# A change to a kernel

A Trainium2 kernel in Tile. Each change is traced through the code before it is run; then its result is given, and at the end why.

## The inputs

From the reference program:

~~~python
D_MODEL = 1024
BATCH = 1
SEQ = 128
DEPTH = 2
DEC_BATCH = 1
DEC_SEQ = 256
PAST_LEN = 128
GRID_W = 64
NA_HEADS = 8
NA_DH = 64
NA_ROWS = 8
NA_COLS = 16
NA_QCOL_BLOCK = 16
NA_KCOL_BLOCK = 32
DIFF_HEADS = 4
DIFF_DH = 64
RET_HEADS = 8
RET_DH = 64
RET_CHUNK = 128
LRU_WIDTH = 512
LRU_BLOCKS = 8
LRU_CONV = 4
LRU_C = 8.0
N_BRANCH = 4
BRANCH_W = 512
D_FF = 4 * D_MODEL
ROPE_BASE = 10000.0
QUERY_BLOCK = 128
EPS = 1e-6
NEG_INF = -1e30
NA_W = NA_HEADS * NA_DH
DIFF_QK_W = 2 * DIFF_HEADS * DIFF_DH
DIFF_V_W = DIFF_HEADS * 2 * DIFF_DH
RET_W = RET_HEADS * RET_DH
IN_WIDTHS = (NA_W, NA_W, NA_W, DIFF_QK_W, DIFF_QK_W, DIFF_V_W, RET_W, RET_W, RET_W, RET_W, LRU_WIDTH, LRU_WIDTH, N_BRANCH * D_MODEL)
IN_WIDTH = sum(IN_WIDTHS)
kernel_name = "hybrid_flow_backbone_ctx_prefix_step"
~~~

The reference program's inputs, by name, type and shape:

~~~text
x_prompt: float32 [1, 128, 1024]
x_sample: float32 [1, 256, 1024]
cache_na_k: float32 [1, 2, 8, 128, 64]
cache_na_v: float32 [1, 2, 8, 128, 64]
cache_diff_k: float32 [1, 2, 2, 4, 128, 64]
cache_diff_v: float32 [1, 2, 4, 128, 128]
state_ret_fwd: float32 [1, 2, 8, 64, 64]
state_ret_bwd: float32 [1, 2, 8, 64, 64]
state_lru_fwd: float32 [1, 2, 512]
state_lru_bwd: float32 [1, 2, 512]
c: float32 [1, 1024]
c_ctx: float32 [1024]
ada_w: float32 [2, 1024, 6144]
ada_b: float32 [2, 6144]
norm_mix_pre: float32 [2, 1024]
norm_mix_post: float32 [2, 1024]
norm_ffn_pre: float32 [2, 1024]
norm_ffn_post: float32 [2, 1024]
w_in: float32 [2, 1024, 10240]
na_rpb: float32 [2, 8, 15, 31]
diff_lq1: float32 [2, 64]
diff_lk1: float32 [2, 64]
diff_lq2: float32 [2, 64]
diff_lk2: float32 [2, 64]
diff_norm: float32 [2, 128]
ret_theta_fwd: float32 [2, 8]
ret_theta_bwd: float32 [2, 8]
ret_norm: float32 [2, 512]
lru_conv_w: float32 [2, 4, 512]
lru_conv_b: float32 [2, 512]
lru_wa_fwd: float32 [2, 8, 64, 64]
lru_ba_fwd: float32 [2, 512]
lru_wx_fwd: float32 [2, 8, 64, 64]
lru_bx_fwd: float32 [2, 512]
lru_lam_fwd: float32 [2, 512]
lru_wa_bwd: float32 [2, 8, 64, 64]
lru_ba_bwd: float32 [2, 512]
lru_wx_bwd: float32 [2, 8, 64, 64]
lru_bx_bwd: float32 [2, 512]
lru_lam_bwd: float32 [2, 512]
w_branch: float32 [2, 4, 512, 1024]
w_out: float32 [2, 1024, 1024]
mlp_w1: float32 [2, 1024, 4096]
mlp_w2: float32 [2, 4096, 1024]
~~~

## The kernel

This version passes the check below. Parts that the changes do not touch are left out, as marked.

~~~python
import math
from contextlib import ExitStack
import numpy as np
import concourse.bass as bass
import concourse.tile as tile
from concourse import mybir
from concourse._compat import with_exitstack
F32 = mybir.dt.float32
F32R = mybir.dt.float32r
AF = mybir.ActivationFunctionType
ALU = mybir.AluOpType
PSUM = bass.MemoryType.PSUM
DRAM = bass.MemoryType.DRAM
DEPTH = 2
D = 1024
KT = D // 128
NTOK = 384
EPS = 1e-6
GELU_C = math.sqrt(2.0 / math.pi)
C_ID, C_ROT, C_MASK, C_COS, C_SIN, C_REL, C_IO, C_ZF, C_ZB, C_END = (
    0, 128, 256, 320, 576, 832, 1216, 1472, 1473, 1474)
R_MIX, R_FFN, R_CB, R_CW, R_BAF, R_BXF, R_LF, R_BAB, R_BXB, R_LB, R_SF, R_SB, R_RN, R_DN, R_END = (
# ... lines 23 to 49 left out
class Clock:
    HOP = 0.08
    def __init__(self):
        self.eng = dict(PE=0.0, ACT=0.0, DVE=0.0, POOL=0.0, SP=0.0, DMA=0.0)
        self.ready, self.used, self.slots = {}, {}, {}
    def alloc(self, t, tag, bufs):
        live = self.slots.setdefault(tag, [])
        free = 0.0
        if len(live) >= bufs:
            old = min(live, key=lambda n: self.used[n])
            live.remove(old)
            free = self.used[old]
        live.append(t.name)
        self.ready[t.name] = self.used[t.name] = free
        return t
    def at(self, needs):
        return max((x if isinstance(x, float) else self.ready.get(x.name, 0.0) + self.HOP for x in needs), default=0.0)
    def free(self, tag, bufs, n):
        u = sorted(self.used[x] for x in self.slots.get(tag, []))
        u = [0.0] * (bufs - len(u)) + u
        return u[n - 1]
    def note(self, eng, cost, outs, ins, dma=0.0):
        s = self.eng[eng]
        for a in ins:
# ... lines 74 to 77 left out
        self.eng[eng] = e
# ... lines 79 to 86 left out
def _size(a):
    n = 1
    for s in a.shape[1:]:
        n *= s
    return n
class Engine:
    def __init__(self, clock, raw, key):
        self.clock, self.raw, self.key = clock, raw, key
    def __getattr__(self, name):
        f = getattr(self.raw, name)
        def call(*a, **k):
            r = f(*a, **k)
            aps = [x for x in (*a, *k.values()) if hasattr(x, "space")]
            outs = [aps[0]]
            if "accum_out" in k:
                outs.append(k["accum_out"])
            if name == "tensor_tensor_reduce":
                outs.append(aps[-1])
            self.clock.note(self.key, self.cost(name, aps, k), outs, aps[1:], self.moved(name, aps))
            return r
        return call
    def moved(self, name, aps):
        if name != "dma_start":
            return 0.0
        return _size(aps[0]) * aps[0].shape[0] * 4 / 330e3
    def cost(self, name, aps, k):
# ... lines 113 to 133 left out
        return 0.07 + n / 960
def run(gen):
    for _ in gen:
        pass
@with_exitstack
def hybrid_flow_kernel(ctx: ExitStack, tc: tile.TileContext, I, O):
    nc = tc.nc
    cp = ctx.enter_context(tc.tile_pool(name="cp", bufs=1))
    wp = ctx.enter_context(tc.tile_pool(name="wp", bufs=1))
    sp = ctx.enter_context(tc.tile_pool(name="sp", bufs=1))
    ps = ctx.enter_context(tc.tile_pool(name="ps", bufs=1, space=PSUM))
    dp = ctx.enter_context(tc.tile_pool(name="dp", bufs=1, space=DRAM))
    ctx.enter_context(tc.manual_schedule())
    clock = Clock()
    ACT, DVE, POOL = (Engine(clock, e, k) for e, k in ((nc.scalar, "ACT"), (nc.vector, "DVE"), (nc.gpsimd, "POOL")))
    PE, SP = Engine(clock, nc.tensor, "PE"), Engine(clock, nc.sync, "SP")
    act, dve, pool, mm = ACT.activation, DVE, POOL, PE.matmul
    BUFS = {"raw": 2, "wh": 3, "wl": 3}
    def wtile(shape, dt, tag):
        return clock.alloc(wp.tile(shape, dt, tag=tag, name=tag, bufs=BUFS[tag]), tag, BUFS[tag])
    def stile(shape, tag, bufs, dt=F32):
        return clock.alloc(sp.tile(shape, dt, tag=tag, name=tag, bufs=bufs), tag, bufs)
    def ctile(tag):
        return stile([128, 392], tag, 4)
    def tmp():
        return stile([128, 392], "tmp", 9)
    def half():
        return stile([128, 512], "half", 4)
    def big():
        return stile([128, 1024], "big", 4)
    def small(n, tag="small", bufs=24):
        return stile([128, n], tag, bufs)
    NB = dict(y=6, mm=2)
    def bank(tag="y"):
        return clock.alloc(ps.tile([128, 512], F32, tag=tag, name=tag, bufs=NB[tag]), tag, NB[tag])
    cst = cp.tile([128, C_END], F32, name="cst")
# ... lines 170 to 175 left out
    def transpose(out, in_, n=128):
        PE.transpose(out, in_, ident[0:n, 0:n])
    condT = cp.tile([128, KT, 32], F32, name="condT")
# ... lines 179 to 186 left out
    mhalf = cp.tile([128, 8], F32, name="mhalf")
    pool.memset(mhalf, -0.5)
    def rstd_(ss, n, width):
        v = small(n)
        dve.tensor_scalar(v, ss, 1.0 / width, EPS, op0=ALU.mult, op1=ALU.add)
        r = small(n)
        pool.tensor_tensor(r, v, mhalf[:, 0:n], op=ALU.pow)
        return r
    def x_src(l, t):
        if l == 0:
            return I["x_prompt"][0] if t == 0 else I["x_sample"][0, (t - 1) * 128:t * 128]
        return xscr[t * 128:(t + 1) * 128]
    xscr = dp.tile([NTOK, D], F32, name="xscr")
    def load_x(l):
        xs = []
        for t in range(3):
            x = big()
            SP.dma_start(x, x_src(l, t))
            xs.append(x)
        return xs
# ... lines 207 to 221 left out
    def turn_rows(r, pp):
        p = bank()
        transpose(p[:, 0:R_END], r, R_END)
        act(pp, p[:, 0:R_END], AF.Copy)
    def stage_params():
# ... lines 227 to 276 left out
        lp = cp.tile([128, 48], F32, name="lp")
# ... lines 278 to 289 left out
        for l in range(DEPTH):
            pp = pps[l]
            li = 0.8 - 0.6 * math.exp(-0.3 * l)
            nlam = cp.tile([128, 1], F32, name=f"nlam{l}")
            dve.tensor_sub(nlam, e2[:, 2 * l + 1:2 * l + 2], e2[:, 2 * l:2 * l + 1])
            dve.tensor_scalar(nlam, nlam, -li, None, op0=ALU.add)
            hb = cp.tile([128, 24], F32, name=f"hb{l}")
            dve.tensor_scalar(hb, pp[:, R_BAF:R_BAF + 24], 0.5, None, op0=ALU.mult)
            dn = cp.tile([128, 1], F32, name=f"dn{l}")
            dve.tensor_scalar(dn, pp[:, R_DN:R_DN + 1], 1.0 - li, None, op0=ALU.mult)
            rn = cp.tile([128, 4], F32, name=f"rn{l}")
            dve.tensor_scalar(rn, pp[:, R_RN:R_RN + 4], 0.5, None, op0=ALU.mult)
            lg = lp[:, 16 * l:16 * l + 16].rearrange("p (d h) -> p d h", d=2)
            lgc = cp.tile([128, 2, 4], F32, name=f"lgc{l}")
            dve.tensor_copy(lgc[0:64], lg[0:64, :, 0::2])
            dve.tensor_copy(lgc[64:128], lg[64:128, :, 1::2])
            nlb = cp.tile([128, 8], F32, name=f"nlb{l}")
            dve.tensor_scalar(nlb, lg[:, 1], -1.0, None, op0=ALU.mult)
            zt = cp.tile([128, 8, 2], F32, name=f"zt{l}")
            for d, col in enumerate((C_ZF, C_ZB)):
                dve.tensor_scalar(zt[:, :, d], lg[:, d], cst[:, col:col + 1], None, op0=ALU.mult)
            act(zt, zt, AF.Exp)
            LP[l].update(nlam=nlam, hb=hb, dn=dn, rn=rn, lg=lg, nlb=nlb, lgc=lgc, zt=zt,
                         kl=lp[:, 32 + 8 * l:40 + 8 * l].rearrange("p (d j) -> p d j", d=2))
            yield
    loads = []
    state = dict(load=0, split=0, held=0)
    LA = 2
    queue, active, stream = [], [], []
    LIMIT = (8, 4)
    BACKLOG = 2.0
    def add_load(src, view, pieces):
        ld = dict(src=src, view=view, pieces=[], raw=None, left=len(pieces))
        for sl, dims, fn, pre in pieces:
            ld["pieces"].append(dict(load=ld, sl=sl, dims=dims, fn=fn, pre=pre, op=None, whole=False, home=None))
        loads.append(ld)
    def issue_loads(n):
        while state["load"] < min(n, len(loads)):
            i = state["load"]
            if i >= BUFS["raw"] and loads[i - BUFS["raw"]]["left"]:
                break
            ld = loads[i]
            raw = wtile([128, 2048], F32, "raw")
            ld["raw"] = ld["view"](raw)
            SP.dma_start(ld["raw"], ld["src"])
            state["load"] += 1
    def split(hi, lo, s):
        t, n = clock.eng, _size(s)
        if t["DVE"] + n / 1920 + n / 960 < t["ACT"] + n / 1200:
            dve.tensor_copy(hi, s)
        else:
            act(hi, s, AF.Copy)
        dve.tensor_sub(lo, s, hi)
    def half_of(v, n):
        if isinstance(v, list):
            return v[n]
        return v[:, n] if len(v.shape) == 3 else v[:, n * 512:(n + 1) * 512]
    def home_bia():
        b = [stile([128, 640], "bia", 4, F32R)[:, 0:512] for _ in range(4)]
        return b[0:2], b[2:4]
    def home_sbd():
        return [[b[:, 0:512], b[:, 512:1024]] for b in (stile([128, 1024], "sbd", 1, F32R), stile([128, 1024], "big", 4, F32R))]
    def ahead(i):
        n = LA
        while i + 1 < len(stream) and (n or stream[i + 1]["home"]):
            i += 1
            n -= stream[i]["home"] is None
        return i
    def prepare(i):
        while state["split"] <= min(i, len(stream) - 1):
            p = stream[state["split"]]
            ld = p["load"]
            if ld["raw"] is None:
                issue_loads(state["load"] + 1)
                if ld["raw"] is None:
                    break
            if p["sl"] is None:
                p["op"] = (ld["raw"],)
            else:
                s = p["sl"](ld["raw"])
                if p["home"]:
                    hi, lo = p["home"]()
                    for n in range(2):
                        split(hi[n], lo[n], half_of(s, n))
                else:
                    hi = p["dims"](wtile([128, 1024], F32R, "wh"))
                    lo = p["dims"](wtile([128, 1024], F32R, "wl"))
                    split(hi, lo, s)
                p["op"] = (hi, lo)
                ld["left"] -= 1
            state["split"] += 1
        issue_loads(len(loads))
    def later(gen, tag, cap=(0, 0)):
        task = dict(gen=gen, tag=tag, cap=cap, need=())
        if cap == (0, 0):
            active.append(task)
        else:
            queue.append(task)
    def advance(task):
        r = next(task["gen"], "end")
        if r == "end":
            active.remove(task)
        else:
            task["need"] = r or ()
    def admit():
        while queue and all(sum(t["cap"][i] for t in active) + queue[0]["cap"][i] <= LIMIT[i] for i in range(2)):
            active.append(queue.pop(0))
    def poll():
        admit()
        for task in list(active):
            now = clock.eng["PE"]
            if max(clock.eng["DVE"], clock.eng["ACT"]) > now + BACKLOG or clock.free("y", 6, 2) > now or state["held"] > 4:
                return
            need = task["need"]
            if need() if callable(need) else clock.at(need) <= now:
                advance(task)
    def drain_side(tag):
        while any(t["tag"] == tag for t in queue + active):
            admit()
            for task in list(active):
                if not callable(task["need"]) or task["need"]():
                    advance(task)
    def run_stream():
        stream.extend(p for ld in loads for p in ld["pieces"])
        i = 0
        while i < len(stream):
            p = stream[i]
            prepare(ahead(i))
            if p["pre"]:
                p["pre"]()
            poll()
            if p["whole"]:
# ... lines 422 to 430 left out
            i += n
    def greedy(gens):
        todo = [[g, next(g)] for g in gens]
        while todo:
            c = min(todo, key=lambda c: clock.at(c[1]))
            r = next(c[0], "end")
            if r == "end":
                todo.remove(c)
            else:
                c[1] = r
    def hl_tiles():
        return (stile([128, KT, NTOK], "hh", 1, F32R), stile([128, KT, NTOK], "hl", 1, F32R))
    def halves(v):
        return v[:, 0:512], v[:, 512:1024]
    def sum_squares(parts):
        ss = small(2)
        for n in range(2):
            act(half(), parts[n], AF.Square, accum_out=ss[:, n:n + 1])
        return ss
    def rstd_row(ss):
        v, r = small(1), small(1)
        dve.tensor_add(v, ss[:, 0:1], ss[:, 1:2])
        dve.tensor_scalar(v, v, 1.0 / D, EPS, op0=ALU.mult, op1=ALU.add)
        pool.tensor_tensor(r, v, mhalf[:, 0:1], op=ALU.pow)
        return r
    def post_norm(x, t, y, G):
        yield y
        ss = sum_squares(y)
        yield (ss,)
        r = rstd_row(ss)
        q = min(t, 1)
        xs = halves(x)
        yield (r,)
        d = half()
        dve.scalar_tensor_tensor(d, y[0], r, G[q][0], op0=ALU.mult, op1=ALU.mult)
        dve.tensor_add(xs[0], xs[0], d)
        yield (r,)
        d = half()
        dve.scalar_tensor_tensor(d, y[1], r, G[q][1], op0=ALU.mult, op1=ALU.mult)
        dve.tensor_add(xs[1], xs[1], d)
# ... lines 471 to 484 left out
    def pre_norm_b(t, H, AB, ps_):
        q = min(t, 1)
        hh, hl = H
        dst = slice(t * 128, (t + 1) * 128)
        for n in range(2):
            p = ps_[n]
            yield (p,)
            A, B = AB
            hf = half()
            on_act = clock.eng["ACT"] < clock.eng["DVE"]
            for j in range(4):
                k = n * 4 + j
                s = slice(j * 128, (j + 1) * 128)
                if on_act:
                    act(hf[:, s], p[:, s], AF.Identity, scale=A[:, k, q:q + 1], bias=B[:, k, q:q + 1])
                else:
                    dve.tensor_scalar(hf[:, s], p[:, s], A[:, k, q:q + 1], B[:, k, q:q + 1], op0=ALU.mult, op1=ALU.add)
            hv = hf.rearrange("p (j c) -> p j c", j=4)
            yield (hf,)
            split(hh[:, n * 4:n * 4 + 4, dst], hl[:, n * 4:n * 4 + 4, dst], hv)
    def pre_norm(x, t, H, AB, tag):
        out = []
        yield from pre_norm_a(x, tag, out)
        yield from pre_norm_b(t, H, AB, out)
    def add_ada(l, g, done, now):
        st = {}
        def start():
            br, pr = half(), half() if g else None
            dve.memset(br, 0.0)
            if g:
                dve.memset(pr, 1.0)
            for q in range(2):
                ACT.dma_start(br[q::32], I["ada_b"][l, g * 2048:(g + 1) * 2048].rearrange("(g c) -> g c", g=4))
                if g:
                    gain = I["norm_mix_post" if g == 1 else "norm_ffn_post"][l].rearrange("(g c) -> g c", g=2)
                    r0 = 0 if g == 1 else 64
                    ACT.dma_start(pr[r0 + q:r0 + q + 33:32], gain)
            st["br"], st["pr"] = br, pr
        def piece(k):
            def fn(raw):
                yield
                if k == 0:
                    state["held"] += 1
                    st["acc"] = bank()
                if k == (0 if now else KT - 3):
                    start()
                for c in range(4):
                    mm(st["acc"][32 * c:32 * c + 32], condT[:, k], raw[:, c * 512:(c + 1) * 512],
                       start=k == 0, stop=k == KT - 1, tile_position=(0, 32 * c))
                if k == KT - 1:
                    R = stile([128, 512], "R", 2) if g else half()
                    dve.tensor_add(R, st["acc"], st["br"])
                    state["held"] -= 1
                    if g:
                        dve.tensor_mul(R, R, st["pr"])
                    def finish():
                        yield (R,)
                        p = bank()
                        for j in range(4):
                            transpose(p[:, j * 128:(j + 1) * 128], R[:, j * 128:(j + 1) * 128])
                        mod = stile([128, 4, 4, 2], "mod", 4)
                        pv = p.rearrange("p (j g q) -> p g j q", j=4, g=4)
                        for c in range(4):
                            dve.tensor_copy(mod[:, c], pv[:, c, :, 0:2])
                        done(R, mod)
                    if now:
                        run(finish())
                    else:
                        later(finish(), "ada")
            return fn
# ... lines 555 to 557 left out
    def scale_cols(mod, c0, pp, row):
        A = stile([128, KT, 2], "A", 2)
        sc = mod[:, c0:c0 + 2].rearrange("p g j q -> p (g j) q")
        for q in range(2):
            dve.scalar_tensor_tensor(A[:, :, q], sc[:, :, q], 1.0, pp[:, row:row + 8], op0=ALU.add, op1=ALU.mult)
        return A
    def gain_tiles(R, r0):
        G = []
        for q in range(2):
            g = []
            for n in range(2):
                t = stile([128, 512], "v", 6)
                s = R[r0 + 32 * n + q:r0 + 32 * n + q + 1, :]
                SP.dma_start(t, bass.AP(tensor=s.tensor, offset=s.offset, ap=[list(s.ap[0]), [0, 128], [1, 512]]))
                g.append(t)
            G.append(g)
        return G
    def triple(p, pairs):
        n = len(pairs)
        for i, (ah, al, bh, bl) in enumerate(pairs):
            mm(p, ah, bh, start=i == 0, stop=False)
            mm(p, ah, bl, start=False, stop=False)
            mm(p, al, bh, start=False, stop=i == n - 1)
            if i % 2:
                yield
    def add_proj_cm(l, c0, n, H, evac, pre=None):
        def piece(i):
            def fn(hi, lo):
                p = bank("mm")[:, 0:NTOK]
                hh, hl = H()
                yield from triple(p, [(hi[:, k], lo[:, k], hh[:, k], hl[:, k]) for k in range(KT)])
                evac(i, p)
            return fn
        for i in range(0, n, 2):
            src = I["w_in"][l][:, c0 + i * 128:c0 + i * 128 + 256].rearrange("(k p) c -> p k c", p=128)
            add_load(src, lambda raw: raw.rearrange("p (k c) -> p k c", k=KT),
                     [((lambda v, s=s: v[:, :, s * 128:(s + 1) * 128]),
                       (lambda t: t.rearrange("p (k c) -> p k c", k=KT)),
                       piece(i + s), pre if i + s == 0 else None) for s in range(2)])
    def add_proj_tm(l, c0, H, evac, first=False):
        st = {}
        def part(kq, t, hi, lo):
            hh, hl = H()
            if kq == 0:
                st[t] = bank()
                state["held"] += 1
            tk = slice(t * 128, (t + 1) * 128)
            p = st[t]
            for kk in range(2):
                k = kq * 2 + kk
                wh, wl = half_of(hi, kk), half_of(lo, kk)
                mm(p, hh[:, k, tk], wh, start=k == 0, stop=False)
                mm(p, hl[:, k, tk], wh, start=False, stop=False)
                mm(p, hh[:, k, tk], wl, start=False, stop=k == KT - 1)
            if kq == 3:
                evac(t, p)
                state["held"] -= 1
        def piece(kq):
            def fn(hi, lo):
                for t in range(3):
                    part(kq, t, hi, lo)
                    yield
            return fn
        for khalf in range(2):
            src = I["w_in"][l][khalf * 512:(khalf + 1) * 512, c0:c0 + 512].rearrange("(k p) c -> p k c", p=128)
            add_load(src, lambda raw: raw.rearrange("p (k c) -> p k c", k=4),
                     [((lambda v, s=s: v[:, 2 * s:2 * s + 2]), (lambda t: t.rearrange("p (k c) -> p k c", k=2)),
                       piece(khalf * 2 + s), None) for s in range(2)])
        loads[-1]["pieces"][1]["home"] = home_bia if first else None
        return part
    def add_layer(l):
        S = {}
        P = lambda k: LP[l][k]
        def vtile():
            return stile([128, 512], "v", 6)
        def heads(v, n):
            return v.rearrange("p (h d) -> p h d", h=n)
        def v_evac(name, out=None, n=8):
            S[name] = [None] * 3
            def ev(t, p):
                v = vtile()
                act(v, p, AF.Copy)
                S[name][t] = v
                if t == 0 and out is not None:
                    ACT.dma_start(out.rearrange("h t d -> t h d"), heads(v, n))
            return ev
        def load_ctx(kname, vname, comps):
            kr = half()
            if comps:
                ACT.dma_start(kr.rearrange("p (c h d) -> p c h d", c=2, h=4)[:, 0], I[kname][0, l, 0].rearrange("h t d -> t h d"))
                ACT.dma_start(kr.rearrange("p (c h d) -> p c h d", c=2, h=4)[:, 1], I[kname][0, l, 1].rearrange("h t d -> t h d"))
                vh = 4
            else:
                ACT.dma_start(heads(kr, 8), I[kname][0, l].rearrange("h t d -> t h d"))
                vh = 8
            vc = stile([128, 512], "vctx", 1)
            ACT.dma_start(heads(vc, vh), I[vname][0, l].rearrange("h t d -> t h d"))
            return kr, vc
        def ctx_task(key, kname, vname, comps):
            kr, vc = load_ctx(kname, vname, comps)
            yield (kr,)
            p = bank()
            for j in range(4):
                transpose(p[:, j * 128:(j + 1) * 128], kr[:, j * 128:(j + 1) * 128])
            kc = stile([128, 4, 128], "kctx", 1)
            act(kc, p.rearrange("p (j c) -> p j c", j=4), AF.Copy)
            S[key] = kc, vc
        def key_out(tiles, outs):
            yield tiles
            p = bank()
            for j in range(4):
                transpose(p[:, j * 128:(j + 1) * 128], tiles[j][:, 0:128])
            ko = half()
            act(ko, p, AF.Copy)
            n = 8 // len(outs)
            for i, o in enumerate(outs):
                ACT.dma_start(o, heads(ko[:, i * (512 // len(outs)):(i + 1) * (512 // len(outs))], n))
        def softmax_exp(sc, W):
            nm = small(1)
            dve.tensor_reduce(nm, sc, mybir.AxisListType.X, ALU.max, negate=True)
            e = tmp()[:, 0:W]
            sm = small(1)
            act(e, sc, AF.Exp, bias=nm, accum_out=sm)
            return e, sm
        def inverse(sm):
            r = small(1)
            dve.reciprocal(r, sm)
            return r
        S["dq"], S["dk"] = [None] * 4, [None] * 4
        def rope(x):
            p = bank()[:, 0:256]
            mm(p, rot, x[:, 128:384], start=True, stop=True)
            a = tmp()[:, 0:256]
            pool.tensor_tensor(a, x[:, 128:384], cst[:, C_COS:C_COS + 256], op=ALU.mult)
            b = tmp()[:, 0:256]
            dve.tensor_mul(b, p, cst[:, C_SIN:C_SIN + 256])
            dve.tensor_add(x[:, 128:384], a, b)
        def rope_task(x):
            yield (x,)
            rope(x)
        def dq_evac(i, p):
            t = ctile("setA_q")
            act(t[:, 0:NTOK], p, AF.Copy, scale=0.125)
            S["dq"][i] = t
            if i == 0:
                lru_load()
                later(ctx_task("dctx", "cache_diff_k", "cache_diff_v", True), "yB")
            later(rope_task(t), "yB")
        def dk_evac(i, p):
            t = ctile("setA_k")
            act(t[:, 0:NTOK], p, AF.Copy)
            S["dk"][i] = t
            later(rope_task(t), "yB")
            if i == 3:
                later(key_out(S["dk"], [O["df_k"][0, l, c].rearrange("h t d -> t h d") for c in range(2)]), "yB")
                for h in range(4):
                    later(diff_head(h), "yB", (4, 1))
                later(S["split_yB"](), "yB")
# ... lines 716 to 723 left out
            def combine(er):
                (e0, s0), (e1, s1) = er
                yield (s0, s1)
                r0, r1 = inverse(s0), inverse(s1)
                r1l = small(1)
                dve.tensor_mul(r1l, r1, P("nlam"))
                dve.tensor_scalar(e0, e0, r0, None, op0=ALU.mult)
                dve.scalar_tensor_tensor(e0, e1, r1l, e0, op0=ALU.mult, op1=ALU.add)
                return e0
            def sample(t):
                er = []
                for c in range(2):
                    s = bank()[:, 0:384]
                    lq = q[c][rs, 128 + 128 * t:256 + 128 * t]
                    mm(s[:, 0:256], lq, k[c][rs, 128:384], start=True, stop=True)
                    mm(s[:, 256:384], lq, S["dctx"][0][rs, js[c]], start=True, stop=True)
                    er.append(softmax_exp(s, 384))
                return (yield from combine(er))
            def put(a, t):
                p = bank()
                for b in range(3):
                    transpose(p[:, b * 128:(b + 1) * 128], a[:, b * 128:(b + 1) * 128])
                act(atv[:, :, t], p[:, 0:384].rearrange("p (b c) -> p b c", b=3), AF.Copy)
# ... lines 747 to 800 left out
        NL = 386
        def atile():
            return stile([128, 392], "acc", 8)
# ... lines 804 to 810 left out
            xd = ctile("setB_x")
# ... lines 812 to 816 left out
        def gelu(a, gv):
            yield (a,)
            dve.tensor_scalar(a, a, 0.044715, 1.0, op0=ALU.mult, op1=ALU.add)
            dve.tensor_mul(a, a, gv)
            yield (a,)
            act(a, a, AF.Tanh, scale=GELU_C)
            yield (a,)
            dve.scalar_tensor_tensor(gv, a, 1.0, gv, op0=ALU.add, op1=ALU.mult)
        def lg_evac(j, p):
            g = ctile("setB_g")
            gv = g[:, 0:NTOK]
            act(gv, p, AF.Copy)
            a = atile()[:, 0:NTOK]
            act(a, p, AF.Square)
            S["gg"][j] = g
            later(gelu(a, gv), "yB")
            later(lru_tile(j), "yD", (7, 0))
            if j == 3:
                later(S["split_yD"](), "yD")
        def lru_w(m):
            return S["bia"][m][:, 128:384].rearrange("p (j e) -> p j e", j=4)
        def lru_load():
            S["bia"] = [stile([128, 640], "bia", 4) for _ in range(4)]
            for b in S["bia"]:
                pool.memset(b[:, 0:128], 0.0)
                pool.memset(b[:, 512:640], 0.0)
            for m, n in enumerate(("lru_wa_fwd", "lru_wx_fwd", "lru_wa_bwd", "lru_wx_bwd")):
                ACT.dma_start(lru_w(m), I[n][l].rearrange("(j q) d e -> (q d) j e", q=2))
# ... lines 845 to 924 left out
        def rq_evac(j, p):
            if j == 0:
                later(ctx_task("nctx", "cache_na_k", "cache_na_v", False), "yA")
            t = ctile("setA_q")
            act(t[:, 0:NTOK], p, AF.Copy)
            S["rq"][j] = t
        def rk_evac(j, p):
            t = ctile("setA_k")
            act(t[:, 0:NTOK], p, AF.Copy, scale=0.125)
            S["rk"][j] = t
            later(ret_pair(j), "yC", (6, 2))
            if j == 3:
                later(S["split_yC"](), "yC")
# ... lines 938 to 1022 left out
        def backward(t):
            return t[:, 128:384].rearrange("p (r c) -> p r c", r=4)[:, :, ::-1]
        def nq_evac(i, p):
            t = ctile("setB_x")
            act(t[:, 0:128], p[:, 0:128], AF.Copy, scale=0.125)
            act(backward(t), p[:, 128:384].rearrange("p (r c) -> p r c", r=4), AF.Copy, scale=0.125)
            S["nq"][i] = t
            if i == 0:
                na_bias(0)
                na_bias(1)
        def nk_evac(i, p):
            t = ctile("setB_g")
            act(t[:, 0:NTOK], p, AF.Copy)
            S["nk"][i] = t
            later(na_pair(i), "yA", (6, 2))
            if i == 3:
                later(key_out(S["nk"], [O["na_k"][0, l].rearrange("h t d -> t h d")]), "yA")
                later(S["split_yA"](), "yA")
        def na_bias(j):
            rpb = I["na_rpb"]
            for hh in range(2):
                b = S["bia"][2 * (j % 2) + hh][:, 128:512]
                for par in range(2):
                    off = rpb.offset + ((l * 8 + 2 * j + hh) * 15 + 5 - par) * 31 - 48
                    ACT.dma_start(b[64 * par:64 * par + 64].rearrange("p (j c) -> p j c", j=6),
                                        bass.AP(tensor=rpb.tensor, offset=off, ap=[[1, 64], [31, 6], [1, 64]]))
# ... lines 1049 to 1075 left out
            def scaled(es):
                yield [s for _, s in es]
                for z, sm in es:
                    dve.tensor_scalar(z, z, inverse(sm), None, op0=ALU.mult)
                return [z for z, _ in es]
            def put(es, t):
                order = (0, 1, 2) if t == 0 else (2, 0, 1)
                for hh in range(2):
                    p = bank()
                    for c in range(3):
                        transpose(p[:, order[c] * 128:(order[c] + 1) * 128], es[hh][:, c * 128:(c + 1) * 128])
                    act(ptv[hh][:, :, t], p[:, 0:384].rearrange("p (b c) -> p b c", b=3), AF.Copy)
# ... lines 1088 to 1127 left out
        acc, th = {}, {}
        def gate_evac(i, p):
            t = stile([128, NTOK], "th", 4)
            act(t, p, AF.Tanh, scale=0.5)
            th[i] = t
        def split_m(d):
            mh, ml = S["M"]
            act(mh[:, d], acc[d], AF.Copy, scale=0.5)
            dve.scalar_tensor_tensor(ml[:, d], acc[d], 0.5, mh[:, d], op0=ALU.mult, op1=ALU.subtract)
        def add_gate_branch(bi, ykey, first, last):
            Y = {}
            def split_y(j):
                yh, yl = stile([128, NTOK], "yh", 4, F32R), stile([128, NTOK], "yl", 4, F32R)
                split(yh, yl, S[ykey][j])
                Y["h"].append(yh)
                Y["l"].append(yl)
            def split_task():
                Y["h"], Y["l"] = [], []
                yield lambda: S["yfree"]
                S["yfree"] = False
                for j in range(4):
                    yield lambda: S[ykey][j] is not None
                    split_y(j)
            def need_y():
                drain_side(ykey)
            def piece(dd):
                def fn(hi, lo):
                    for s in range(2):
                        d = 2 * dd + s
                        p = bank("mm")[:, 0:NTOK]
                        c = slice(s * 128, (s + 1) * 128)
                        yield from triple(p, [(hi[:, k, c], lo[:, k, c], Y["h"][k], Y["l"][k]) for k in range(4)])
                        if first:
                            acc[d] = atile()[:, 0:NTOK]
                            dve.scalar_tensor_tensor(acc[d], th[d], 1.0, p, op0=ALU.add, op1=ALU.mult)
                        else:
                            t = th[d]
                            dve.scalar_tensor_tensor(t, t, 1.0, p, op0=ALU.add, op1=ALU.mult)
                            (dve if last else pool).tensor_tensor(acc[d], acc[d], t, op=ALU.add)
                    if dd == 3:
                        S["yfree"] = True
                    if last and dd == 2:
                        S["M"] = hl_tiles()
                    if last and dd >= 2:
                        for d in range(4) if dd == 2 else range(4, 8):
                            split_m(d)
                return fn
# ... lines 1175 to 1181 left out
            S["split_" + ykey] = split_task
        def out_mm(k, t, hi, lo):
            mh, ml = S["M"]
            tk = slice(t * 128, (t + 1) * 128)
            for n in range(2):
                p, wh, wl = S["y"][t][n], half_of(hi, n), half_of(lo, n)
                mm(p, mh[:, k, tk], wh, start=k == 0, stop=False)
                mm(p, ml[:, k, tk], wh, start=False, stop=False)
                mm(p, mh[:, k, tk], wl, start=False, stop=k == KT - 1)
        def add_out():
            def piece(k):
                def fn(hi, lo):
                    if k == 0:
                        S["y"] = [[bank() for _ in range(2)] for _ in range(3)]
                    for t in range(3):
                        out_mm(k, t, hi, lo)
                        yield
                return fn
            def first():
                S["X"] = load_x(l)
                S["G"] = gain_tiles(G[(l, 1)][0], 0)
                S["A2"] = scale_cols(G[(l, 2)][1], 0, pps[l], R_FFN)
                S["B2"] = G[(l, 1)][1][:, 2:4].rearrange("p g j q -> p (g j) q")
            for k in range(0, KT, 2):
                src = I["w_out"][l][k * 128:(k + 2) * 128].rearrange("(k p) c -> p k c", p=128)
                add_load(src, lambda raw: raw.rearrange("p (k c) -> p k c", k=2),
                         [((lambda v, s=s: v[:, s]), (lambda t: t), piece(k + s), first if k + s == 0 else None)
                          for s in range(2)])
            tail = loads[-2]["pieces"][0]
            tail["home"], loads[-2]["pieces"][1]["home"] = home_bia, home_sbd
            tail["whole"], tail["fn"] = True, out_tail
        def out_tail(i):
            prepare(i + 4)
            ops = [stream[i + s]["op"] for s in range(4)]
            for t in range(3):
                for s in range(4):
                    out_mm(KT - 4 + s, t, *ops[s])
            S["H2"] = S["M"]
            up_p = [bank("mm") for _ in range(2)]
            end = clock.eng["PE"]
            def ups(tk):
                for s in range(2):
                    run(up_mm(up_p[s], tk, *stream[i + 4 + s]["op"]))
            def rows_(t):
                yield from post_norm(S["X"][t], t, S["y"][t], S["G"])
                yield from pre_norm(S["X"][t], t, S["H2"], (S["A2"], S["B2"]), "y")
                yield (S["H2"][1],)
                if t == 0:
                    ups(slice(0, 128))
            def more():
                yield (end,)
                prepare(i + 5)
            greedy([rows_(0), more(), rows_(1), rows_(2)])
            ups(slice(128, 384))
            for s in range(2):
                up_evac(s, up_p[s])
            S["G2"] = gain_tiles(G[(l, 2)][0], 64)
            S["z"] = [[bank() for _ in range(2)] for _ in range(3)]
            return 6
        s_ = {}
        def up_mm(p, tk, hi, lo):
            hh, hl = S["H2"]
            yield from triple(p[:, tk], [(hi[:, k], lo[:, k], hh[:, k, tk], hl[:, k, tk]) for k in range(KT)])
        def up_evac(f, p):
            p = p[:, 0:NTOK]
            r = tmp()[:, 0:NTOK]
            act(r, p, AF.Relu)
            dve.tensor_mul(r, r, p)
            sh = stile([128, NTOK], "yh", 4, F32R)
            sl = stile([128, NTOK], "yl", 4, F32R)
            act(sh, r, AF.Copy)
            dve.tensor_sub(sl, r, sh)
            s_[f] = (sh, sl)
        def down_mm(f, t, hi, lo):
            sh, sl = s_[f]
            tk = slice(t * 128, (t + 1) * 128)
            for n in range(2):
                p, wh, wl = S["z"][t][n], half_of(hi, n), half_of(lo, n)
                mm(p, sh[:, tk], wh, start=f == 0, stop=False)
                mm(p, sl[:, tk], wh, start=False, stop=False)
                mm(p, sh[:, tk], wl, start=False, stop=f == 31)
        def add_mlp():
            def up(f):
                def fn(hi, lo):
                    p = bank("mm")
                    yield from up_mm(p, slice(0, NTOK), hi, lo)
                    up_evac(f, p)
                return fn
            def down(f):
                def fn(hi, lo):
                    for t in range(3):
                        down_mm(f, t, hi, lo)
                        yield
                return fn
            def w1(f):
                src = I["mlp_w1"][l][:, f * 128:f * 128 + 256].rearrange("(k p) c -> p k c", p=128)
                add_load(src, lambda raw: raw.rearrange("p (k c) -> p k c", k=KT),
                         [((lambda v, s=s: v[:, :, s * 128:(s + 1) * 128]),
                           (lambda t: t.rearrange("p (k c) -> p k c", k=KT)), up(f + s), None) for s in range(2)])
            def w2(f):
                src = I["mlp_w2"][l][f * 128:f * 128 + 256].rearrange("(k p) c -> p k c", p=128)
                add_load(src, lambda raw: raw.rearrange("p (k c) -> p k c", k=2),
                         [((lambda v, s=s: v[:, s]), (lambda t: t), down(f + s), None) for s in range(2)])
            for f in range(0, 28, 2):
                w1(f)
                w2(f)
            for f in (28, 30):
                w1(f)
            for f in (28, 30):
                w2(f)
            tail = loads[-2]["pieces"][0]
            tail["home"], loads[-2]["pieces"][1]["home"] = home_bia, home_sbd
            tail["whole"], tail["fn"] = True, mlp_tail
        def mlp_tail(i):
            prepare(i + 4)
            ops = [stream[i + s]["op"] for s in range(4) if i + s < len(stream)]
            for t in range(3):
                for s in range(4):
                    down_mm(28 + s, t, *ops[s])
            nxt = layers[l + 1] if l + 1 < DEPTH else None
            if nxt is None:
                def out(t):
                    yield from post_norm(S["X"][t], t, S["z"][t], S["G2"])
                    dst = O["y_p"][0] if t == 0 else O["y_s"][0, (t - 1) * 128:t * 128]
                    SP.dma_start(dst, S["X"][t])
                greedy([out(t) for t in range(3)])
                return 4
            H = nxt["S"]["H"] = hl_tiles()
            nxt["S"]["hst"] = stile([128, 8], "hst", 2)
            A, B = mix_cols(l + 1)
            end = clock.eng["PE"]
            def rows_(t):
                yield from post_norm(S["X"][t], t, S["z"][t], S["G2"])
                SP.dma_start(xscr[t * 128:(t + 1) * 128], S["X"][t])
                yield from pre_norm(S["X"][t], t, H, (A, B), "mm")
                yield (H[1],)
                for kq in range(4):
                    nxt["first"](kq, t, *stream[i + 4 + kq]["op"])
            def more():
                yield (end,)
                prepare(i + 5)
                yield (end + 1.2,)
                prepare(i + 7)
            greedy([rows_(0), more(), rows_(1), rows_(2)])
            return 8
        def H():
            return S["H"]
        col = lambda b: b * 512
        first = add_proj_tm(l, col(5), H, v_evac("dv", O["df_v"][0, l], 4), True)
        add_proj_cm(l, col(3), 4, H, dq_evac)
        add_proj_cm(l, col(4), 4, H, dk_evac)
        add_proj_cm(l, col(10), 4, H, lx_evac)
        add_proj_cm(l, col(11), 4, H, lg_evac)
        add_proj_cm(l, col(9), 4, H, rg_evac)
        add_proj_tm(l, col(8), H, v_evac("rv"))
        add_gate_branch(1, "yB", True, False)
        add_proj_cm(l, col(6), 4, H, rq_evac)
        add_proj_cm(l, col(7), 4, H, rk_evac)
        add_gate_branch(3, "yD", False, False)
        add_proj_tm(l, col(2), H, v_evac("nv", O["na_v"][0, l], 8))
        add_proj_cm(l, col(0), 4, H, nq_evac)
        add_proj_cm(l, col(1), 4, H, nk_evac)
        add_gate_branch(2, "yC", False, False)
        add_gate_branch(0, "yA", False, True)
        add_out()
        n_mixer = len(loads)
        add_mlp()
        return dict(S=S, first=first, n_mixer=n_mixer)
    G = {}
    layers = []
    row0 = stage_rows(0)
    pps = [cp.tile([128, R_END], F32, name=f"pp{l}") for l in range(DEPTH)]
    LP = [dict(pp=pp) for pp in pps]
    def mix_cols(l):
        mod = G[(l, 0)][1]
        return scale_cols(mod, 2, pps[l], R_MIX), mod[:, 0:2].rearrange("p g j q -> p (g j) q")
    def ada(l, g, now=False):
        def done(R, mod):
            G[(l, g)] = (R, mod)
        add_ada(l, g, done, now)
    def take(f, *a):
        n = len(loads)
        r = f(*a)
        out = loads[n:]
        del loads[n:]
        return r, out
    ada(0, 0, True)
    start_at = len(loads)
    for l in range(DEPTH):
        ad = []
# ... lines 1372 to 1374 left out
        lay, body = take(add_layer, l)
        lay["n_mixer"] -= len(loads)
        layers.append(lay)
        for i, ld in enumerate(body):
            loads.append(ld)
            if 4 <= i < lay["n_mixer"] - 6 and ad:
                loads.append(ad.pop(0))
        assert not ad
    issue_loads(2)
    X = load_x(0)
    S0 = layers[0]["S"]
    S0["H"] = hl_tiles()
    S0["hst"] = stile([128, 8], "hst", 2)
    AB = []
    turned = [[], [], []]
    def early_norm():
        greedy([pre_norm_a(X[t], "mm" if t == 2 else "y", turned[t]) for t in range(3)])
    loads[7]["pieces"][0]["pre"] = early_norm
    def start(i):
        SP.dma_start(cst[:, 128:C_END], I["const"][:, 128:C_END])
        turn_rows(row0, pps[0])
        AB.extend(mix_cols(0))
        def rows_(t):
            yield from pre_norm_b(t, S0["H"], AB, turned[t])
            yield (S0["H"][1],)
            for kq in range(4):
                layers[0]["first"](kq, t, *stream[i + kq]["op"])
        greedy([rows_(t) for t in range(3)])
        later(stage_params(), "yB")
        return 4
    p0 = loads[start_at]["pieces"][0]
    p0["whole"], p0["fn"] = True, start
    run_stream()
_INS = ['x_prompt', 'x_sample', 'cache_na_k', 'cache_na_v', 'cache_diff_k', 'cache_diff_v', 'state_ret_fwd',
        'state_ret_bwd', 'state_lru_fwd', 'state_lru_bwd', 'c', 'c_ctx', 'ada_w', 'ada_b', 'norm_mix_pre',
        'norm_mix_post', 'norm_ffn_pre', 'norm_ffn_post', 'w_in', 'na_rpb', 'diff_lq1', 'diff_lk1', 'diff_lq2',
        'diff_lk2', 'diff_norm', 'ret_theta_fwd', 'ret_theta_bwd', 'ret_norm', 'lru_conv_w', 'lru_conv_b',
        'lru_wa_fwd', 'lru_ba_fwd', 'lru_wx_fwd', 'lru_bx_fwd', 'lru_lam_fwd', 'lru_wa_bwd', 'lru_ba_bwd',
        'lru_wx_bwd', 'lru_bx_bwd', 'lru_lam_bwd', 'w_branch', 'w_out', 'mlp_w1', 'mlp_w2']
_OUTS = [('y_p', (1, 128, 1024)), ('y_s', (1, 256, 1024)),
# ... lines 1415 to 1418 left out
def kernel(**inputs):
    import concourse.bacc as _bacc
    from concourse.bass_utils import run_bass_kernel_spmd as _run
    nc = _bacc.Bacc("TRN2", target_bir_lowering=False, num_devices=1)
    arrays, ins, outs = {}, {}, {}
    for name in _INS + ["const"]:
        a = shape_constants() if name == "const" else np.ascontiguousarray(inputs[name])
        arrays[f"in_{name}"] = a
        ins[name] = nc.dram_tensor(f"in_{name}", a.shape, mybir.dt.from_np(a.dtype), kind="ExternalInput").ap()
    for name, shape in _OUTS:
        outs[name] = nc.dram_tensor(f"out_{name}", shape, F32, kind="ExternalOutput").ap()
# ... lines 1430 to 1434 left out
~~~

## The check

Each version is built for the chip and then run in the instruction-level simulator with its race detector on. The run must end, and the outputs must be finite and agree with the reference within bounds. A version can fail by a data race, a semaphore race, a deadlock, NaN or inf, wrong values, a read of memory that it has not written, or a refusal by the build. The simulator fills memory that was never written with NaN and refuses most reads of bytes that still belong to an earlier tile. Tile gives a tile its slot at its first write; tiles of one tag take their slots in the order in which the code first writes them, while other ready work may be reordered; a deadlock over slots is found when the kernel is built. The race detector takes semaphore waits and drains, with what follows from them, as order. Queue order serves between TensorE's matmuls and transposes, except in the row-tile case below; on another engine it does not order a compute instruction's write after an earlier compute instruction's read, whatever the distance. It also counts as data races, when nothing orders them, two engines on one PSUM bank and 32-partition quadrant, reads included; two matmuls from different row tiles of one tiling mode into one bank and quadrant; and two Pool instructions in which different Q7 cores both read or both write the same 16 partitions, the cores being counted from each operand's start partition. A wait on an engine's compute instruction covers its earlier compute instructions. Most reads of SBUF or PSUM bytes last written under another tensor's name are refused, padding included.

## Change 1, to the kernel above

~~~diff
--- before.py
+++ after.py
@@ -321,7 +321,7 @@
     def add_load(src, view, pieces):
         ld = dict(src=src, view=view, pieces=[], raw=None, left=len(pieces))
         for sl, dims, fn, pre in pieces:
-            ld["pieces"].append(dict(load=ld, sl=sl, dims=dims, fn=fn, pre=pre, op=None, whole=False, home=None))
+            ld["pieces"].append(dict(load=ld, sl=sl, dims=dims, fn=fn, pre=pre, op=None, whole=False, home=None, late=False))
         loads.append(ld)
     def issue_loads(n):
         while state["load"] < min(n, len(loads)):
@@ -349,9 +349,18 @@
         return b[0:2], b[2:4]
     def home_sbd():
         return [[b[:, 0:512], b[:, 512:1024]] for b in (stile([128, 1024], "sbd", 1, F32R), stile([128, 1024], "big", 4, F32R))]
+    def home_256(tags):
+        def home():
+            return [[stile([128, 392], t, n, F32R)[:, 0:256] for _ in range(4)] for t, n in tags]
+        return home
+    HOMES = [None, home_256((("setA_q", 4), ("setA_k", 4))), home_256((("setB_x", 4), ("setB_g", 4))),
+             home_256((("acc", 8), ("acc", 8)))]
+    def mark_first(pieces):
+        for i, pc in enumerate(pieces):
+            pc["home"], pc["late"] = HOMES[i], i > 0
     def ahead(i):
         n = LA
-        while i + 1 < len(stream) and (n or stream[i + 1]["home"]):
+        while i + 1 < len(stream) and not stream[i + 1]["late"] and (n or stream[i + 1]["home"]):
             i += 1
             n -= stream[i]["home"] is None
         return i
@@ -369,7 +378,7 @@
                 s = p["sl"](ld["raw"])
                 if p["home"]:
                     hi, lo = p["home"]()
-                    for n in range(2):
+                    for n in range(len(hi)):
                         split(hi[n], lo[n], half_of(s, n))
                 else:
                     hi = p["dims"](wtile([128, 1024], F32R, "wh"))
@@ -379,6 +388,12 @@
                 ld["left"] -= 1
             state["split"] += 1
         issue_loads(len(loads))
+    def prepare_steps(i, n, at):
+        for j in range(i, n):
+            ld = stream[j]["load"]
+            issue_loads(len(loads))
+            yield (ld["raw"],) if stream[j]["home"] else (ld["raw"], at)
+            prepare(j)
     def later(gen, tag, cap=(0, 0)):
         task = dict(gen=gen, tag=tag, cap=cap, need=())
         if cap == (0, 0):
@@ -596,21 +611,22 @@
                        piece(i + s), pre if i + s == 0 else None) for s in range(2)])
     def add_proj_tm(l, c0, H, evac, first=False):
         st = {}
-        def part(kq, t, hi, lo):
+        def part(i, t, hi, lo):
             hh, hl = H()
-            if kq == 0:
+            if i == 0:
                 st[t] = bank()
                 state["held"] += 1
             tk = slice(t * 128, (t + 1) * 128)
-            p = st[t]
-            for kk in range(2):
-                k = kq * 2 + kk
+            p = st[t][:, (i % 2) * 256:(i % 2) * 256 + 256] if first else st[t]
+            n, k0 = (4, (i // 2) * 4) if first else (2, i * 2)
+            for kk in range(n):
+                k = k0 + kk
                 wh, wl = half_of(hi, kk), half_of(lo, kk)
-                mm(p, hh[:, k, tk], wh, start=k == 0, stop=False)
+                mm(p, hh[:, k, tk], wh, start=i + kk == 0, stop=False)
                 mm(p, hl[:, k, tk], wh, start=False, stop=False)
-                mm(p, hh[:, k, tk], wl, start=False, stop=k == KT - 1)
-            if kq == 3:
-                evac(t, p)
+                mm(p, hh[:, k, tk], wl, start=False, stop=i == 3 and kk == n - 1)
+            if i == 3:
+                evac(t, st[t])
                 state["held"] -= 1
         def piece(kq):
             def fn(hi, lo):
@@ -620,10 +636,16 @@
             return fn
         for khalf in range(2):
             src = I["w_in"][l][khalf * 512:(khalf + 1) * 512, c0:c0 + 512].rearrange("(k p) c -> p k c", p=128)
+            if first:
+                cut = [((lambda v, s=s: v[:, :, s * 256:(s + 1) * 256]), (lambda t: t.rearrange("p (k c) -> p k c", k=4)))
+                       for s in range(2)]
+            else:
+                cut = [((lambda v, s=s: v[:, 2 * s:2 * s + 2]), (lambda t: t.rearrange("p (k c) -> p k c", k=2)))
+                       for s in range(2)]
             add_load(src, lambda raw: raw.rearrange("p (k c) -> p k c", k=4),
-                     [((lambda v, s=s: v[:, 2 * s:2 * s + 2]), (lambda t: t.rearrange("p (k c) -> p k c", k=2)),
-                       piece(khalf * 2 + s), None) for s in range(2)])
-        loads[-1]["pieces"][1]["home"] = home_bia if first else None
+                     [(*cut[s], piece(khalf * 2 + s), None) for s in range(2)])
+        if first:
+            mark_first(loads[-2]["pieces"] + loads[-1]["pieces"])
         return part
     def add_layer(l):
         S = {}
@@ -1217,27 +1239,46 @@
                 for s in range(4):
                     out_mm(KT - 4 + s, t, *ops[s])
             S["H2"] = S["M"]
-            up_p = [bank("mm") for _ in range(2)]
             end = clock.eng["PE"]
-            def ups(tk):
-                for s in range(2):
-                    run(up_mm(up_p[s], tk, *stream[i + 4 + s]["op"]))
+            for f in range(4):
+                s_[f] = (stile([128, NTOK], "yh", 4, F32R), stile([128, NTOK], "yl", 4, F32R))
             def rows_(t):
                 yield from post_norm(S["X"][t], t, S["y"][t], S["G"])
                 yield from pre_norm(S["X"][t], t, S["H2"], (S["A2"], S["B2"]), "y")
                 yield (S["H2"][1],)
-                if t == 0:
-                    ups(slice(0, 128))
-            def more():
-                yield (end,)
-                prepare(i + 5)
-            greedy([rows_(0), more(), rows_(1), rows_(2)])
-            ups(slice(128, 384))
-            for s in range(2):
-                up_evac(s, up_p[s])
+                hh, hl = S["H2"]
+                tk = slice(t * 128, (t + 1) * 128)
+                p = bank("mm")
+                for s in range(4):
+                    while stream[i + 4 + s]["op"] is None:
+                        yield (clock.eng["PE"] + 0.5,)
+                    hi, lo = stream[i + 4 + s]["op"]
+                    c = slice((s // 2) * 256, (s // 2) * 256 + 256)
+                    for kk in range(4):
+                        k = (s % 2) * 4 + kk
+                        wh, wl = half_of(hi, kk), half_of(lo, kk)
+                        mm(p[:, c], hh[:, k, tk], wh, start=s + kk == 0, stop=False)
+                        mm(p[:, c], hl[:, k, tk], wh, start=False, stop=False)
+                        mm(p[:, c], hh[:, k, tk], wl, start=False, stop=s == 3 and kk == 3)
+                    yield (clock.eng["PE"],)
+                yield (p,)
+                r = half()
+                act(r, p, AF.Relu)
+                dve.tensor_mul(r, r, p)
+                yield (r,)
+                p = bank()
+                for f in range(4):
+                    transpose(p[:, f * 128:(f + 1) * 128], r[:, f * 128:(f + 1) * 128])
+                for f in range(4):
+                    yield (p,)
+                    sh, sl = s_[f]
+                    q = p[:, f * 128:(f + 1) * 128]
+                    act(sh[:, tk], q, AF.Copy)
+                    dve.tensor_sub(sl[:, tk], q, sh[:, tk])
+            greedy([rows_(0), prepare_steps(i + 5, i + 10, end), rows_(1), rows_(2)])
             S["G2"] = gain_tiles(G[(l, 2)][0], 64)
             S["z"] = [[bank() for _ in range(2)] for _ in range(3)]
-            return 6
+            return 8
         s_ = {}
         def up_mm(p, tk, hi, lo):
             hh, hl = S["H2"]
@@ -1282,7 +1323,17 @@
                 src = I["mlp_w2"][l][f * 128:f * 128 + 256].rearrange("(k p) c -> p k c", p=128)
                 add_load(src, lambda raw: raw.rearrange("p (k c) -> p k c", k=2),
                          [((lambda v, s=s: v[:, s]), (lambda t: t), down(f + s), None) for s in range(2)])
-            for f in range(0, 28, 2):
+            n = len(loads)
+            for f in (0, 2):
+                w1(f)
+            mark_first(loads[n]["pieces"] + loads[n + 1]["pieces"])
+            for ld in loads[n:]:
+                for s, pc in enumerate(ld["pieces"]):
+                    pc["sl"] = lambda v, s=s: v[:, 4 * s:4 * s + 4]
+                    pc["dims"] = lambda t: t.rearrange("p (k c) -> p k c", k=4)
+            for f in (0, 2):
+                w2(f)
+            for f in range(4, 28, 2):
                 w1(f)
                 w2(f)
             for f in (28, 30):
@@ -1315,14 +1366,12 @@
                 SP.dma_start(xscr[t * 128:(t + 1) * 128], S["X"][t])
                 yield from pre_norm(S["X"][t], t, H, (A, B), "mm")
                 yield (H[1],)
-                for kq in range(4):
-                    nxt["first"](kq, t, *stream[i + 4 + kq]["op"])
-            def more():
-                yield (end,)
-                prepare(i + 5)
-                yield (end + 1.2,)
-                prepare(i + 7)
-            greedy([rows_(0), more(), rows_(1), rows_(2)])
+                for s in range(4):
+                    while stream[i + 4 + s]["op"] is None:
+                        yield (clock.eng["PE"] + 0.5,)
+                    nxt["first"](s, t, *stream[i + 4 + s]["op"])
+                    yield (clock.eng["PE"],)
+            greedy([rows_(0), prepare_steps(i + 5, i + 10, end), rows_(1), rows_(2)])
             return 8
         def H():
             return S["H"]
@@ -1397,9 +1446,12 @@
         def rows_(t):
             yield from pre_norm_b(t, S0["H"], AB, turned[t])
             yield (S0["H"][1],)
-            for kq in range(4):
-                layers[0]["first"](kq, t, *stream[i + kq]["op"])
-        greedy([rows_(t) for t in range(3)])
+            for s in range(4):
+                while stream[i + s]["op"] is None:
+                    yield (clock.eng["PE"] + 0.5,)
+                layers[0]["first"](s, t, *stream[i + s]["op"])
+                yield (clock.eng["PE"],)
+        greedy([rows_(0), prepare_steps(i, i + 6, 0.0), rows_(1), rows_(2)])
         later(stage_params(), "yB")
         return 4
     p0 = loads[start_at]["pieces"][0]
~~~

### Trace

1. Hunks in order.
- `add_load`: new field `late`.
- `home_256`, `HOMES`, `mark_first`, `ahead`: weights go into tags setA_q, setA_k, setB_x, setB_g (4 slots each) and acc (8), as [128, 256] F32R. A late piece stops the look-ahead.
- `prepare`: `range(len(hi))`. `prepare_steps`: a generator that splits pieces inside `greedy`.
- `add_proj_tm`: when `first`, pieces are cut by column half, with 4 k each.
- `out_tail`: four up tiles computed token-major in a bank of tag mm, then transposed into yh/yl.
- `add_mlp`: order w1(0), w1(2), w2(0), w2(2), then pairs from 4.
- `mlp_tail`, `start`: rows wait on `op` and yield per piece.

2. Shapes. For first pieces, `v[:, :, s*256:(s+1)*256]` is [128, 4, 256], and `half_of(s, n)` gives [128, 256] for n = 0..3. `home` returns a list of 4 hi and 4 lo tiles, each cut to 256, which matches. Piece 0 has home None: a 1024-wide wh tile viewed k=4, c=256. For the old homes `len(hi)` is 2, as before.

3. Index arithmetic of `part` for first. i=0: k 0..3, columns 0:256. i=1: k 0..3, columns 256:512. i=2: k 4..7, columns 0:256. i=3: k 4..7, columns 256:512. Load `khalf` supplies rows khalf*512, which agrees with `(i // 2) * 4`. For the non-first form n=2, k0=2i; start only at i=0, kk=0, and stop at k=7, as before.

4. Is the second column half started wrongly? Only `i + kk == 0` has start. The Trainium skill's PSUM page says that a first matmul clears the bits of the whole bank over its quadrants, and that later groups on disjoint columns then overwrite where the bit is clear. Columns 256:512 therefore overwrite on i=1 and add on i=3. M is 128, so all quadrants are covered. `evac` reads the full bank after i=3. The same pattern in `out_tail` (s=0,1 on columns 0:256, s=2,3 on 256:512) is right too.

5. Up weights. w1(f) view is k=8, c=256; `v[:, 4*s:4*s+4]` takes a k half. In `out_tail`, s//2 is the load (columns 0 or 256 of the 512) and s%2 the k half, so `k = (s % 2) * 4 + kk` fits. Out is tokens × 512 up columns. Transposing 128-column block f gives tile f as [128 channels, 128 tokens], written to `sh[:, tk]`. `down_mm(f)` reads `s_[f]` for f=0..3, all three token slices written. Relu times p is the squared relu of `up_evac`.

6. Operands. `act(sh[:, tk], q, AF.Copy)` reads PSUM; `tensor_sub(sl, q, sh)` has one PSUM input. Both outputs are F32R tiles, as matmul operands were before. Transpose input r is F32, like the others. ACT and DVE on one bank: Tile serializes two engines on one bank of a tensor, so the copy for f+1 does not meet the subtraction for f.

7. Are home slots still in use? At `out_tail` the mixer's setA, setB and acc tiles have had their last reads: the four `drain_side` calls ran the branch tasks, and `split_m` read every `acc[d]`. At `mlp_tail` the earlier contents are the w1 pieces, whose matmuls are already issued. At `start` they are fresh. `dq_evac`, `lx_evac` and `atile` come after all rows have issued. Reads stay inside the written 256 columns.

8. wh/wl slots (3). In a tail, i and i+1 have homes; i+2, i+3, i+4 take three; i+5..i+7 have homes; i+8 and i+9 reuse i+2 and i+3, whose matmuls precede. yh/yl: four tiles before the rows; the next, f=4, comes after down 0..3. No excess.

9. Can `prepare_steps` yield a None raw? With loads La (i,i+1), Lb, Lc (i+4,i+5), Ld, Le: after `prepare(i+4)`, La and Lb have left 0, so Lc and Ld are issued. Le needs Lc done, and i+5 completes Lc before i+8 is asked. At `start`, L1 needs ada load 7 consumed, which the earlier look-ahead needed as well; L2 follows once i+1 is split. The line that lowers `left` for ada pieces is among the left-out lines of `run_stream`.

10. Can the polling loop spin? A blocked row yields `PE + 0.5`, and PE does not move while it is blocked unless another row issues PE work; if the raw and what the other rows wait for are all ready later than that, `greedy` picks the row for ever. In the tails Lc and Ld were requested before about four pieces of matmuls, so pieces i+5..i+7 are ready early; they omit `at`. In `start`, L1 is one load behind L0, while ada's finish, the norm and two weight pieces from L0 precede the first need of it. The margin looks positive, but `cost` and `note` are partly hidden.

11. Tag mm has two banks, and three rows of `out_tail` each take one. Rows yield after every piece, so row 2 could issue its first matmul while rows 0 and 1 still lack pieces. That write would wait for row 0's bank, whose release needs row 0's later matmuls on PE. In strict PE order that is a cycle. The rows are staggered by their norm work on ACT and DVE, several microseconds each, against roughly 5 µs of matmuls per row. However, `(S["H2"][1],)` names the whole tile, so its time can converge across rows. Tile may move other ready work past a blocked first write, but how `manual_schedule` treats this is not printed. The question remains open.

12. Tag y: the six banks of S["y"] are freed two by two by `post_norm` before that row's `pre_norm` takes two, and the transpose bank comes after those two are read. Never over six live. `half`: a row past its norm holds one, fewer than inside the norm. In `mlp_tail` each `st[t]` follows its row's freed z banks.

13. Weighing. Arithmetic, start flags, homes and slots close. The riskiest new access is the third row's mm bank in `out_tail`; a slot deadlock there is possible but depends on clock numbers not shown, as does the polling loop. No fault is certain, so the forecast is a pass, with deadlock the likeliest failure.

Verdict before the run: it passes the check (chance of passing: 63 in 100).

### Result

The version passed the check.

## Why change 1 passed

A near version deadlocked:

~~~text
DeadlockException: Deadlock detected!
Tile wh_5762 (needed by I-5764, InstActivation from kernel.py::98) is waiting for a slot of tag 'wh' (without tag= or offset=, a tile's tag is its name) of pool 'wp' (bufs=3); all of that tag's slots are held by wh_5560, wh_5752, wh_5756.
Tile raw_6103 (needed by I-6104, InstDMACopy from kernel.py::98) is waiting for a slot of tag 'raw' (without tag= or offset=, a tile's tag is its name) of pool 'wp' (bufs=2); all of that tag's slots are held by raw_5694, raw_5760.
If the tiles on a line above must be live at the same time, raise bufs= for their tag or give some of them another tag.
  line 1482, in kernel: with tile.TileContext(nc) as tc:
~~~

From that version to this one:

~~~diff
--- before.py
+++ after.py
@@ -623,7 +623,7 @@
                 k = k0 + kk
                 wh, wl = half_of(hi, kk), half_of(lo, kk)
-                mm(p, hh[:, k, tk], wh, start=k == 0, stop=False)
+                mm(p, hh[:, k, tk], wh, start=i + kk == 0, stop=False)
                 mm(p, hl[:, k, tk], wh, start=False, stop=False)
-                mm(p, hh[:, k, tk], wl, start=False, stop=k == KT - 1)
+                mm(p, hh[:, k, tk], wl, start=False, stop=i == 3 and kk == n - 1)
             if i == 3:
                 evac(t, st[t])
@@ -1258,7 +1258,7 @@
                         k = (s % 2) * 4 + kk
                         wh, wl = half_of(hi, kk), half_of(lo, kk)
-                        mm(p[:, c], hh[:, k, tk], wh, start=k == 0, stop=False)
+                        mm(p[:, c], hh[:, k, tk], wh, start=s + kk == 0, stop=False)
                         mm(p[:, c], hl[:, k, tk], wh, start=False, stop=False)
-                        mm(p[:, c], hh[:, k, tk], wl, start=False, stop=k == KT - 1)
+                        mm(p[:, c], hh[:, k, tk], wl, start=False, stop=s == 3 and kk == 3)
                     yield (clock.eng["PE"],)
                 yield (p,)
@@ -1276,5 +1276,5 @@
                     act(sh[:, tk], q, AF.Copy)
                     dve.tensor_sub(sl[:, tk], q, sh[:, tk])
-            greedy([rows_(0), prepare_steps(i + 5, i + 11, end), rows_(1), rows_(2)])
+            greedy([rows_(0), prepare_steps(i + 5, i + 10, end), rows_(1), rows_(2)])
             S["G2"] = gain_tiles(G[(l, 2)][0], 64)
             S["z"] = [[bank() for _ in range(2)] for _ in range(3)]
~~~

The message names the three-slot tag `wh`, and the line that differs for it is in `out_tail`. Pieces i and i+1 have homes, so i+2, i+3 and i+4 take the three slots. Pieces i+5 to i+7 have homes again. `prepare_steps(i + 5, i + 10, end)` stops at i+9, so its two `wh` writes replace i+2 and i+3, whose `out_mm` calls stand before `greedy`. Piece i+4 is read by all three rows inside `greedy`. The next write, for i+10, comes only after `greedy` has emitted every row.

The near version passed `i + 11` as the end, so it also split i+10 inside `greedy`. That split needs the slot of i+4 and can be emitted before a later row's matmuls and ACT work. The message fits: `wh_5762`, first written by an InstActivation, waits while `wh_5560`, `wh_5752` and `wh_5756` hold the slots. Likely these are i+10, i+4, i+8 and i+9; the message does not name pieces. The blocked ACT instruction would then hold back row work on which i+4's release depends. The `raw` line is likely a consequence, since a load waits for splits.

The other lines that differ set start and stop flags and take no slot. They remove a second fault, which this message does not report. With `start=k == 0` in `part`, the first matmul of i=1 would clear the written bits of the whole bank, so i=2 would overwrite columns 0:256 instead of adding to them; step 4 of the trace covers the form that passed.

The rule, from the check's description of Tile and the message: a first write takes a slot only after the old tile's readers are done. The build found this, so the simulator did not run that version.

On a chip. No chip run of this version is shown, and a pass in the simulator leaves that open.

The trace in hindsight. Step 8 decided it: three slots, taken by i+2, i+3, i+4, with "i+8 and i+9 reuse i+2 and i+3, whose matmuls precede". It stopped short of saying that one more piece would hit i+4, and step 13 ranked the `mm` bank as riskier. The pass settles the doubts of steps 10 and 11 for the emitted schedule: the polling ended, and the two `mm` banks did not lock. Step 7 rests on left-out branch tasks and on the left-out lines that would call `need_y`, step 9 on `run_stream`, step 12 on `pre_norm_a`. Step 10's margin, and step 11's "several microseconds each", were guesses from costs partly hidden.

To carry over. When a change moves weight preparation in among the rows that use the weights, count for the rotating tag which piece each new write replaces, and check that all that piece's readers are emitted before the write.
